# A change to a kernel

A Trainium2 kernel in raw Bass. Each change is traced through the code before it is run; then its result is given, and at the end why.

## The inputs

From the reference program:

~~~python
D_MODEL = 1024
BATCH = 1
SEQ = 512
DEPTH = 1
DEC_BATCH = 8
DEC_SEQ = 1
PAST_LEN = 2048
PAGE_SIZE = 128
EPS = 1e-6
POOL_WINDOWS = (2, 4, 8, 16)
N_POOL_GROUPS = len(POOL_WINDOWS)
D_POOL = D_MODEL
POOL_GROUP = D_POOL // N_POOL_GROUPS
POOL_HIST = max(POOL_WINDOWS) - 1
ATT_GROUPS = ((128, 1), (512, 4), (2048, 16))
N_ATT_GROUPS = len(ATT_GROUPS)
N_SLOTS = 8
HEAD_DIM = 64
N_HEADS = N_ATT_GROUPS * N_SLOTS
D_ATT = N_HEADS * HEAD_DIM
D_ATT_OUT = N_SLOTS * HEAD_DIM
D_FF = 2816
CONV_W = 3
D_IN = D_POOL + 3 * D_ATT + 2 * D_MODEL
IN_SPLITS = (D_POOL, D_POOL + D_ATT, D_POOL + 2 * D_ATT, D_POOL + 3 * D_ATT, D_POOL + 3 * D_ATT + D_MODEL)
kernel_name = 'hybrid_pool_dilated_attn_convffn_step'
_drawn_inputs = setup_inputs
def setup_inputs(seed: int = 0) -> dict:
    key = jax.random.key(seed)
    ks = jax.random.split(key, 28)
    f32 = jnp.float32
    def nrm(k, shape, s=1.0):
        return jax.random.normal(k, shape, f32) * s
    def gain(k):
        return 1.0 + nrm(k, (DEPTH, D_MODEL), 0.05)
    L = [min(win, PAST_LEN) for win, _ in ATT_GROUPS]
    return {
        'x_prompt': nrm(ks[0], (BATCH, SEQ, D_MODEL)),
        'x_sample': nrm(ks[1], (DEC_BATCH, DEC_SEQ, D_MODEL)),
        'c_prompt': nrm(ks[2], (BATCH, D_MODEL)),
        'c_sample': nrm(ks[3], (DEC_BATCH, D_MODEL)),
        'cache_k_w128': nrm(ks[4], (DEPTH, DEC_BATCH, L[0], N_SLOTS, HEAD_DIM)),
        'cache_v_w128': nrm(ks[5], (DEPTH, DEC_BATCH, L[0], N_SLOTS, HEAD_DIM)),
        'cache_k_w512': nrm(ks[6], (DEPTH, DEC_BATCH, L[1], N_SLOTS, HEAD_DIM)),
        'cache_v_w512': nrm(ks[7], (DEPTH, DEC_BATCH, L[1], N_SLOTS, HEAD_DIM)),
        'cache_k_w2048': nrm(ks[8], (DEPTH, DEC_BATCH, L[2], N_SLOTS, HEAD_DIM)),
        'cache_v_w2048': nrm(ks[9], (DEPTH, DEC_BATCH, L[2], N_SLOTS, HEAD_DIM)),
        'state_pool': nrm(ks[10], (DEPTH, DEC_BATCH, POOL_HIST, D_POOL)),
        'state_conv': nrm(ks[11], (DEPTH, DEC_BATCH, CONV_W - 1, 2 * D_FF)),
        'w_ada': nrm(ks[12], (DEPTH, D_MODEL, 6 * D_MODEL), 0.5 * D_MODEL ** -0.5),
        'b_ada': nrm(ks[13], (DEPTH, 6 * D_MODEL), 0.01),
        'g_pre_mix': gain(ks[14]),
        'g_post_mix': gain(ks[15]),
        'g_pre_ffn': gain(ks[16]),
        'g_post_ffn': gain(ks[17]),
        'w_in': nrm(ks[18], (DEPTH, D_MODEL, D_IN), D_MODEL ** -0.5),
        'w_pool_map': nrm(ks[19], (DEPTH, N_POOL_GROUPS, POOL_GROUP, POOL_GROUP), POOL_GROUP ** -0.5),
        'pool_scale': 1.0 + nrm(ks[20], (DEPTH, D_POOL), 0.1),
        'w_proj_pool': nrm(ks[21], (DEPTH, D_POOL, D_MODEL), D_POOL ** -0.5),
        'w_proj_att': nrm(ks[22], (DEPTH, D_ATT_OUT, D_MODEL), D_ATT_OUT ** -0.5),
        'w_out': nrm(ks[23], (DEPTH, D_MODEL, D_MODEL), D_MODEL ** -0.5),
        'w_up': nrm(ks[24], (DEPTH, D_MODEL, 2 * D_FF), D_MODEL ** -0.5),
        'w_conv': nrm(ks[25], (DEPTH, CONV_W, 2 * D_FF), CONV_W ** -0.5),
        'b_conv': nrm(ks[26], (DEPTH, 2 * D_FF), 0.01),
        'w_down': nrm(ks[27], (DEPTH, D_FF, D_MODEL), D_FF ** -0.5),
    }
def setup_inputs(seed=0):
    import zlib
    import numpy as np
    out = dict(_drawn_inputs(seed))
    spreads = {}
    factors = {'b_ada': 3.604, 'g_post_mix': 4.027, 'g_post_ffn': 4.133, 'b_conv': 8.0}
    for name, (base, spread) in spreads.items():
        noise = np.random.default_rng([zlib.crc32(name.encode()), seed]).standard_normal(out[name].shape)
        drawn = base * np.exp(spread * noise) if base else spread * noise
        out[name] = jnp.asarray(drawn.astype(out[name].dtype))
    for name, factor in factors.items():
        out[name] = (out[name] * factor).astype(out[name].dtype)
    return out
~~~

## The kernel

This version passes the check below. Parts that the changes do not touch are left out, as marked.

~~~python
from contextlib import ExitStack
import concourse.bass as bass
from concourse import mybir
F32 = mybir.dt.float32
F32R = mybir.dt.float32r
BF16 = mybir.dt.bfloat16
ALU = mybir.AluOpType
ACT = mybir.ActivationFunctionType
AX_X = mybir.AxisListType.X
P = 128
D = 1024
KT = D // P
TP = 512
NB = 8
TC = TP + NB
HALF = TC // 2
NS, HD = 8, 64
DA = NS * HD
DILS = (1, 4, 16)
NG = len(DILS)
WINS = tuple(P * d for d in DILS)
PAIRS = NS // 2
# ... lines 23 to 25 left out
FT = FF // P
# ... lines 27 to 34 left out
UW = BLK * P
# ... lines 36 to 38 left out
NU = 15
# ... lines 40 to 48 left out
SADA = 8
OADA = SADA + PAIRS
FIRST, MIDDLE = SADA // 2, OADA // 2
LATE = 12 - MIDDLE
UNITS = (
    [("pair", p, k) for p in range(PAIRS) for k in range(NU)] + [("map", m, 0) for m in range(2)] + [("pp", m, 0) for m in range(8)]
    + [("pa", m, 0) for m in range(4)] + [("out", m, 0) for m in range(8)] + [("up", i, h) for i in range(FT) for h in range(2)]
    + [("down", m, part) for m in range(8) for part in range(3)]
)
# ... lines 58 to 70 stand in the diff
        PLACE[n] = 2
    elif UNITS[n][0] != "map":
        PLACE[n] = 1 - PLACE[max(m for m in PLACE if PLACE[m] < 2)]
LAST = {n: max(m for m in PLACE if m < n and PLACE[m] == PLACE[n]) for n in PLACE if any(PLACE[m] == PLACE[n] for m in PLACE if m < n)}
LAST_ROWS = [(0, slice(0, D // 2)), (0, slice(D // 2, D)), (1, slice(0, D)), (2, slice(0, D)), (3, slice(0, D // 2)), (3, slice(D // 2, D))]
SPLITS = sorted(PLACE)
SPLIT = {n: i for i, n in enumerate(SPLITS)}
# ... lines 78 to 81 left out
def program(nc, ins, outs):
# ... lines 83 to 86 left out
    with ExitStack() as ctx:
        def sem(name):
            return ctx.enter_context(nc.semaphore(name))
        def psum(name, shape):
            return ctx.enter_context(nc.psum_tensor(name, shape, F32))
        top = [2048]
        def region(nbytes):
            at = top[0]
# ... lines 95 to 97 left out
        def put(name, shape, dt, at):
            return nc.alloc_sbuf_tensor_at(name, [P, *shape], dt, offset=at)
# ... lines 100 to 104 left out
        FULL = KT * TC * 4
        r_act = region(2 * FULL)
        act_hi, act_lo = put("act_hi", [KT, TC], F32R, r_act), put("act_lo", [KT, TC], F32R, r_act + FULL)
# ... lines 108 to 111 left out
        x_rows, xsT = put("x_rows", [4, D], F32, r_x), put("xsT", [KT, NB], F32, r_x + 4 * D * 4)
        raw = new("raw", [RAW, UW])
        w_hi = [new(f"w_hi{i}", [UW], F32R) for i in range(2)]
        w_lo = [new(f"w_lo{i}", [UW], F32R) for i in range(2)]
        r_ff = top[0]
        r_z = region(2 * FULL)
        thp, tha = put("thp", [KT, TC], F32, r_z), put("tha", [KT, TC], F32, r_z + FULL)
        xT = put("xT", [KT, TP], F32, r_z)
# ... lines 120 to 122 left out
        uT = put("uT", [KT, TC], F32, r_u)
        mix_hi, mix_lo = act_hi, act_lo
        mix_rows = put("mix_rows", [4, D], F32, r_u)
        r_att = region(9 * TC * 4)
        qkvT = put("qkvT", [9, TC], F32, r_att)
        r_o = region(2 * PAIRS * TC * 4)
        o_hi, o_lo = put("o_hi", [PAIRS, TC], F32R, r_o), put("o_lo", [PAIRS, TC], F32R, r_o + PAIRS * TC * 4)
        ada_rows = new("ada_rows", [4, P])
        r_ada = region(4 * UW * 4)
        vec_rows = put("vec_rows", [3, P], F32, r_ada)
        hist_rows = put("hist_rows", [D], F32, r_ada + 2048)
        AW = KT * 2 * P * 4
        r_more = top[0]
        vN = new("vN", [NG, 4, P])
# ... lines 137 to 143 stand in the diff
            return ada_raw[s if s < SADA else 2 if s == SADA else 8 + s % 2 if s < OADA else 10 + (s - OADA) % 8]
        r_s = top[0]
        w_hi.append(put("w_hi2", [UW], F32R, r_more))
        w_lo.append(put("w_lo2", [UW], F32R, r_more + UW * 4))
        w_hi.append(put("w_hi3", [UW], F32R, r_ada + 8192))
# ... lines 149 to 154 stand in the diff
        x_sq = put("x_sq", [2, D], F32, r_s)
        sq, ssq = put("sq", [2, TC], F32, r_s), put("ssq", [TC], F32, r_s + 2 * TC * 4)
        mixb, un = put("mixb", [2, TC], F32, r_s + 3 * TC * 4), put("un", [4, TP], F32, r_s + 3 * TC * 4)
# ... lines 158 to 170 left out
        eps = new("eps", [1])
# ... lines 172 to 179 left out
        small = new("small", [KT, NB])
        seed = new("seed", [14])
# ... lines 182 to 209 left out
        conv_rows = put("conv_rows", [2 * NB, P], F32, r_ada)
        cst = put("cst", [2, NB * 2 * FT], F32, r_ada + 8192)
        hu_rows = put("hu_rows", [CONV_TAIL, P], F32, r_cv)
        acc = [psum("acc0", [P, 2, 512]), psum("acc1", [P, 2, 512])]
        psS = psum("psS", [P, 1024])
        psT = psum("psT", [P, 1024])
        psA, psM, psE = psS[:, 256:384], psS[:, 768:896], psS[:, 928:992]
        psO = psT[:, 512:768]
        psA_first, psM_first = ([psS[:, at + P * i:at + P * (i + 1)] for i in range(2)] for at in (0, 512))
        psR = acc[0][:, 0, 400:400 + 4 + NB]
        psA_late = [psS[:, 512 * (c % 2):512 * (c % 2) + P] if c < LATE - 1 else psT[:, 512:512 + P] for c in range(LATE)]
        psM_late = [psT[:, P * (c % 2):P * (c % 2 + 1)] for c in range(LATE)]
        def sums_of(c):
            return psA_first[c % 2] if c < FIRST else psA if c < MIDDLE else psA_late[c - MIDDLE]
        def turned_of(c):
            x = psM_first[c % 2] if c < FIRST else psM if c < MIDDLE else psM_late[c - MIDDLE]
            return x.rearrange("p (a b c) -> p a b c", a=2, b=2)[:, :, :, 0:MC]
        def four_tiles(x, c):
# ... lines 228 to 233 stand in the diff
        def halves(x):
            return x.rearrange("p (a b) -> p a b", a=2)
        def by_class(x):
            return x.rearrange("p (r a i) -> p a i r", r=NR, a=2)
        def in_time(x):
            return x.rearrange("p a (i r) -> p a i r", r=NR)
        def blk(x, i):
            return x[:, i * P:(i + 1) * P]
        def cls(x, r):
            return x[:, r * (TC // NR):r * (TC // NR) + P]
        raw_full = [sem(f"raw_full{i}") for i in range(RAW)]
        ada_in = [sem(f"ada_in{i}") for i in range(8)]
        kS_full = [sem(f"kS_full{i}") for i in range(4)]
        vS_full = sem("vS_full")
        ada_done, ada_rowed, folded, ada_out = sem("ada_done"), sem("ada_rowed"), sem("folded"), sem("ada_out")
        q_full, pr_zeroed, pv_done = [sem(f"q_full{i}") for i in range(4)], sem("pr_zeroed"), sem("pv_done")
        masks_ready, o_rowed = sem("masks_ready"), sem("o_rowed")
        hi_ready, lo_ready = sem("hi_ready"), sem("lo_ready")
        unit_done, part_done = sem("unit_done"), sem("part_done")
        acc_free = [sem("acc_free0"), sem("acc_free1")]
        c_loaded, vec_loaded, hist_loaded, conv_loaded = (
            sem(x) for x in ("c_loaded", "vec_loaded", "hist_loaded", "conv_loaded"))
        x_loaded, x_summed = [sem(f"x_loaded{t}") for t in range(4)], sem("x_summed")
        pool_k, pool_step, pooled = sem("pool_constants"), sem("pool_step"), sem("pooled")
        dve_step = sem("dve_step")
        c_tanhed, c_ready, silu_turned, silu_out, vec_turned, vec_out = (
            sem(x) for x in ("c_tanhed", "c_ready", "silu_turned", "silu_out", "vec_turned", "vec_out"))
# ... lines 261 to 266 stand in the diff
        u_ready, act_ready, act_split, x_upd = sem("u_ready"), sem("act_ready"), sem("act_split"), sem("x_upd")
        us_hid, mix_out, mix_turned, rows_out = sem("us_hid"), sem("mix_out"), sem("mix_turned"), sem("rows_out")
        x_new_summed, xs_new_summed, xn_dve, xn_act, xn_turned, xn_taken = (
            sem(x) for x in ("x_new_summed", "xs_new_summed", "xn_dve", "xn_act", "xn_turned", "xn_taken"))
        ys_upd, hsc_ready = sem("ys_upd"), sem("hsc_ready")
        v_turned, k_turned, v_nat, k_nat = sem("v_turned"), sem("k_turned"), sem("v_nat"), sem("k_nat")
        v_out, k_out = [sem(f"v_out{g}") for g in range(NG)], [sem(f"k_out{i}") for i in range(2)]
        scored, maxed, expd, turned, copied, valued, o_taken = (
            sem(x) for x in ("scored", "maxed", "expd", "turned", "copied", "valued", "o_taken"))
        stat_moved, gap_ready, wgt_ready, share_ready, share_spread, o_joined, o_hid, o_lod = (
            sem(x) for x in ("stat_moved", "gap_ready", "wgt_ready", "share_ready", "share_spread", "o_joined", "o_hid", "o_lod"))
        smpT_ready, rows_turned, smp_ready, smp_stored, smp_back, new_rows = (
            sem(x) for x in ("smpT_ready", "rows_turned", "smp_ready", "smp_stored", "smp_back", "new_rows"))
        tail_turned, tail_ready, tail_stored = sem("tail_turned"), sem("tail_ready"), sem("tail_stored")
        pooled_split, mixed_hid, merged, merged_split = sem("pooled_split"), sem("mixed_hid"), sem("merged"), sem("merged_split")
        prod_done, score_sum, smp_in, smp_max, smp_exp = sem("prod_done"), sem("score_sum"), sem("smp_in"), sem("smp_max"), sem("smp_exp")
        o_new_ready, smp_turned, pr_ready, smp_summed, os_hid, os_lod = (
            sem(x) for x in ("o_new_ready", "smp_turned", "pr_ready", "smp_summed", "os_hid", "os_lod"))
        conv_used, conv_turned, ssqd = sem("conv_used"), sem("conv_turned"), sem("ssqd")
        tap1, taps, hu_tailed, gelud, gated, g_hid, g_lod = (
            sem(x) for x in ("tap1", "taps", "hu_tailed", "gelud", "gated", "g_hid", "g_lod"))
        hu_turned, hu_rowed, y_turned, ys_turned, y_ready, ys_ready, y_out = (
            sem(x) for x in ("hu_turned", "hu_rowed", "y_turned", "ys_turned", "y_ready", "ys_ready", "y_out"))
        silu_zeroed, copy_done, rows_done = sem("silu_zeroed"), sem("copy_done"), sem("rows_done")
        block = ctx.enter_context(nc.Block())
# ... lines 292 to 298 stand in the diff
                n = N[u]
                if n >= RAW and n - RAW in SPLIT:
                    sp.wait_ge(lo_ready, SPLIT[n - RAW] + 1)
                elif n >= RAW:
                    sp.wait_ge(unit_done, n - RAW + 1)
                sp.dma_start(raw[:, n % RAW, 0:unit_cols(n)].rearrange("p (k n) -> p k n", n=src.shape[-1]), src).then_inc(raw_full[n % RAW], 16)
# ... lines 305 to 314 stand in the diff
                    sp.wait_ge(hist_turned, 1)
                    sp.wait_ge(vec_turned, 1)
                if s == OADA:
                    sp.wait_ge(pv_done, 1)
                if s == OADA + 2:
                    done(sp, ("pa", 3, 0))
                if s == OADA + 4:
                    sp.wait_ge(merged, 8)
                if s == OADA + 6:
                    sp.wait_ge(merged_split, 8)
                if s >= OADA + 8:
                    sp.wait_ge(ada_done, s - 7)
                lo, hi = ADA[s // 2]
                src = tiles(w_ada)[:, s % 2 * 4:s % 2 * 4 + 4, :]
                if s < SADA:
                    for x, t in enumerate((lo, hi)):
                        sp.dma_start(ada_slot(s)[:, :, 2 * P * x:2 * P * x + 2 * P], src[:, :, t * P:(t + 2) * P]).then_inc(ada_in[s % 8], 16)
                else:
                    sp.dma_start(ada_slot(s)[:, :, :], src[:, :, lo * P:(lo + 4) * P]).then_inc(ada_in[s % 8], 16)
# ... lines 334 to 365 left out
            def pair_unit(n):
                _, p, k = UNITS[n]
                if k < 9:
                    g, part = divmod(k, 3)
                    at = p * P + (D + part * NG * DA + g * DA)
                elif k < 11:
                    at = p * 2 * P + (k - 9) * P
                else:
                    at = p * 2 * P + (D + 3 * NG * DA + (k - 11) // 2 * D + (k - 11) % 2 * P)
                unit(UNITS[n], block_of(w_in, at))
            ada_load(0)
# ... lines 377 to 383 stand in the diff
                g, h = divmod(i, 2)
                return caches[g][kv][0, 4 * h:4 * h + 4].rearrange("b (i e) s d -> i b e (s d)", e=DILS[g])[:, :, 0, :]
            def load_k(i):
                if i < 2:
                    sp.wait_ge(ada_done, OADA - 1 + i)
                if i == 2:
                    done(sp, ("map", 0, 0))
# ... lines 391 to 399 left out
            def beside(n):
                p, k = divmod(n, NU)
                if p < PAIRS:
# ... lines 403 to 420 left out
                    if p == PAIRS - 1 and k in (5, 8):
                        load_k((5, 8).index(k))
                if p and k == 0:
                    store_k(p - 1, 1)
                if p and k == 1:
# ... lines 426 to 432 stand in the diff
                beside(n)
            for i in range(2):
                unit(("map", i, 0), ins["w_pool_map"][0, 2 * i:2 * i + 2].rearrange("g (k p) n -> p (g k) n", p=P))
                beside(PAIRS * NU + i)
            def proj_pool(i):
                unit(("pp", i, 0), block_of(ins["w_proj_pool"][0], i * P))
            def proj_att(i):
                unit(("pa", i, 0), tiles(ins["w_proj_att"][0])[:, :, i * 2 * P:(i + 1) * 2 * P])
            def load_q(i):
                if i == 0:
                    for j in range(2):
                        sp.wait_ge(k_out[j], 16 * PAIRS * NG // 2)
                    for g in range(NG):
                        sp.wait_ge(v_out[g], 16 * PAIRS)
                if i == 1:
                    sp.wait_ge(o_taken, STEPS // 2 * PAIRS)
# ... lines 449 to 453 left out
                sp.dma_start(qS[i][:, :, :], scratch[g, 4 * h:4 * h + 4, :].unsqueeze(0).to_broadcast([P, 4, DA])).then_inc(q_full[i % 4], 16)
# ... lines 455 to 477 left out
            sp.wait_ge(o_lod, PAIRS)
# ... lines 479 to 537 left out
            for g in range(NG):
                sp.wait_ge(v_out[g], 16 * PAIRS)
        @block.gpsimd
        def _(pool):
# ... lines 542 to 602 left out
            for i in range(FT):
                for half in range(2):
                    evacuated(pool, ("up", i, half))
                    pool.tensor_copy(hu_tail[:, i + half * FT:i + half * FT + 1, :], he[half][i % 2][:, 2 + TP - 2:2 + TC].unsqueeze(1)).then_inc(hu_tailed, 1)
        @block.scalar
        def _(act):
            def split(n):
                if n not in SPLIT:
                    return
# ... lines 612 to 619 stand in the diff
            def of(s):
                return accv[SUM[s] % 2]
            act.wait_ge(c_loaded, 32)
            act.activation(c_tanh[0:MC, :], c_rows[0:MC, :], ACT.Tanh, scale=0.5).then_inc(c_tanhed, 1)
# ... lines 624 to 629 stand in the diff
                act.activation(xT[:, k0:k0 + 4, t * P:(t + 1) * P], psT[:, 512 * (i % 2):512 * (i % 2) + 512].rearrange("p (a b) -> p a b", a=4), ACT.Copy).then_inc(x_out, 1)
            act.wait_ge(xs_turned, 1)
            act.activation(xsT[:, :, :], acc[0][:, 1, 256:256 + KT * NB].rearrange("p (a b) -> p a b", a=KT), ACT.Copy).then_inc(xs_out, 1)
            act.wait_ge(vec_turned, 1)
            act.activation(vec[:, :], acc[1][:, 1, 0:3 * 88], ACT.Copy).then_inc(vec_out, 1)
            def root(n):
                c = slice(0, 5 if n == 1 else 4 + NB)
# ... lines 637 to 645 stand in the diff
                act.wait_ge(xr_ready, k + 1)
                act.activation(act_hi[:, k, 0:TP], uT[:, k, 0:TP], ACT.Identity, bias=mod[:, k, PROMPT:MC], scale=a_m[:, k, PROMPT:MC]).then_inc(act_ready, 1)
# ... lines 648 to 654 stand in the diff
                if t >= 2:
                    act.wait_ge(valued, t // 2)
                src, dst = (x.rearrange("p (h c n) -> p h c n", h=2, c=2)[:, :, 1 if j == 0 else 0:2, :] for x in (psT[:, 0:512], PT[:, t % 2, :]))
                act.activation(dst, src, ACT.Copy).then_inc(copied, 1)
# ... lines 659 to 668 left out
            def joined(p):
                act.wait_ge(o_joined, p + 1)
                act.activation(o_hi[:, p, 0:TP], oU[:, 0, :], ACT.Copy).then_inc(o_hid, 1)
            for p in range(PAIRS):
                for what, k in TURN:
                    s = ("pair", p, k)
                    if what == "unit":
# ... lines 676 to 680 left out
                        if k < 9 and k % 3 != 2:
                            scale = 0.125 if k % 3 == 0 else 1.0
                            if k < 3:
                                act.activation(halves(qkvT[:, k, :]), of(s), ACT.Copy, scale=scale).then_inc(free(s), 1)
                            else:
                                act.activation(by_class(qkvT[:, k, :]), in_time(of(s)), ACT.Copy, scale=scale).then_inc(free(s), 1)
# ... lines 687 to 693 stand in the diff
                        act.wait_ge(k_turned, i + 1)
                        if i >= 2:
                            act.wait_ge(k_out[i % 2], 16 * (i // 2))
                        w = 1 if k == 0 else 4
                        act.activation(kN[:, i % 2, 0:w, :].rearrange("p a b -> p (a b)"), psT[:, 512:512 + w * P], ACT.Copy).then_inc(k_nat, 1)
# ... lines 699 to 706 left out
            for pos, (what, m) in enumerate(MID):
                u = (what, m, 0)
                if pos == 1:
                    weights(PAIRS - 1)
                    act.wait_ge(rows_turned, 1)
                    act.activation(smp_rows[0:3 * NG * NB, :], psS[0:3 * NG * NB, 0:DA], ACT.Copy).then_inc(smp_ready, 1)
# ... lines 713 to 716 left out
                if what == "map":
                    for q in range(4):
# ... lines 719 to 723 left out
                        act.activation(halves(mix_hi[:, i, :]), of(("map", i)), ACT.Identity, scale=vec[:, 80 + i:81 + i]).then_inc(mixed_hid, 1)
# ... lines 725 to 730 left out
                def merged_hi(i):
                    act.wait_ge(merged, i + 1)
                    act.activation(act_hi[:, i, :], tha[:, i, :], ACT.Copy).then_inc(act_ready, 1)
                if (what, m) == ("pa", 0):
                    act.wait_ge(smp_summed, 1)
                    act.activation(o_hi[:, :, TP:TC], psT[:, 0:PAIRS * NB].rearrange("p (a b) -> p a b", a=PAIRS), ACT.Copy).then_inc(os_hid, 1)
# ... lines 737 to 746 left out
                if (what, m) == ("pp", 1):
                    act.wait_ge(tail_turned, 1)
                    act.activation(tail_rows[0:TAIL, :], psT[0:TAIL, :], ACT.Copy).then_inc(tail_ready, 1)
            def late_evac(c):
                act.wait_ge(ada_done, OADA + 2 * c + 2)
                act.wait_ge(folded, MIDDLE + c - 1)
                act.activation(ada_rows[:, c % 4, :], sums_of(MIDDLE + c), ACT.Copy).then_inc(ada_rowed, 1)
# ... lines 754 to 760 left out
            def last_rows(n, dst):
                act.wait_ge(mix_turned, n)
                act.activation(dst[:, :, 7 * P:], psX.rearrange("p (a b) -> p a b", a=4), ACT.Copy).then_inc(rows_out, 1)
# ... lines 764 to 796 left out
            for k in range(KT):
                a, b = a_f[:, k, PROMPT:MC], mod[:, 24 + k, PROMPT:MC]
                if k % 2 == 0:
                    act.wait_ge(xn_turned, k + 1)
                    act.activation(act_hi[:, k, 0:TP], psN[0], ACT.Identity, bias=b, scale=a).then_inc(act_ready, 1)
# ... lines 802 to 804 left out
                else:
                    act.wait_ge(u_ready, k // 2 + 1)
                    act.activation(act_hi[:, k, 0:TP], un[:, k % 4, :], ACT.Copy).then_inc(act_ready, 1)
                if k == 0:
                    act.wait_ge(us_ready, 5)
                    act.activation(act_hi[:, :, TP:TC], small[:, :, :], ACT.Copy).then_inc(us_hid, 1)
            split(N["up", 1, 0])
            for i in range(FT):
                m = i % 2
                for half in range(2):
# ... lines 815 to 822 left out
                    act.activation(halves(cv[half][m][:, :]), of(s), ACT.Identity, bias=bc, scale=w2).then_inc(free(s), 1)
# ... lines 824 to 835 left out
                act.activation(g_hi[:, i, :], gm[m][:, :], ACT.Copy).then_inc(g_hid, 1)
            for m in range(8):
# ... lines 838 to 845 left out
                if m == 5:
                    act.wait_ge(hu_turned, 1)
                    act.activation(hu_rows[0:2 * FT, 0:8, :].rearrange("p a b -> p (a b)"), psS[0:2 * FT, :], ACT.Copy).then_inc(hu_rowed, 1)
                    act.wait_ge(hu_turned, 2)
                    act.activation(hu_rows[0:2 * FT, 8:CONV_TAIL, :].rearrange("p a b -> p (a b)"), psT[0:2 * FT, 0:2 * P], ACT.Copy).then_inc(hu_rowed, 1)
# ... lines 851 to 853 left out
            act.activation(ys_rows[0:NB, :], psS[0:NB, :], ACT.Copy).then_inc(ys_ready, 1)
        @block.vector
        def _(dve):
            n = [0]
            def mark(ins_):
                n[0] += 1
                ins_.then_inc(dve_step, 1)
                return n[0]
            def mine():
                dve.wait_ge(dve_step, n[0])
            def split(n):
                if n not in SPLIT:
                    return
                dve.wait_ge(hi_ready, SPLIT[n] + 1)
                cols = unit_cols(n)
                if n in LAST:
# ... lines 870 to 878 stand in the diff
                    dve.wait_ge(folded, c - 1)
                dve.tensor_copy(ada_rows[:, c % 4, :], sums_of(c)).then_inc(ada_rowed, 1)
            def modulation(c):
# ... lines 882 to 884 left out
                dve.tensor_tensor(dst, turned_of(c), four_tiles(vec, c).unsqueeze(3).to_broadcast([P, 2, 2, MC]), ALU.add).then_inc(ada_out, 1)
# ... lines 886 to 890 left out
            dve.scalar_tensor_tensor(c_silu[0:MC, :], c_tanh[0:MC, :], 1.0, c_rows[0:MC, :], ALU.add, ALU.mult).then_inc(c_ready, 1)
# ... lines 892 to 907 left out
            for t in range(4):
                dve.wait_ge(x_loaded[t], 16)
                if t >= 2:
                    dve.wait_ge(x_summed, t - 1)
                dve.tensor_tensor_reduce(x_sq[:, t % 2, :], x_rows[:, t, :], x_rows[:, t, :], 1.0, 0.0, ALU.mult, ALU.add,
                                         x_sum[:, t:t + 1]).then_inc(x_summed, 1)
            dve.wait_ge(xs_loaded, 16)
            dve.wait_ge(x_summed, 3)
            dve.tensor_tensor_reduce(x_sq[0:NB, 0, :], xs_rows[0:NB, :], xs_rows[0:NB, :], 1.0, 0.0, ALU.mult, ALU.add, x_sum[0:NB, 4:5]).then_inc(x_summed, 1)
            def inverse_root(n):
                c = slice(0, 5 if n == 1 else 4 + NB)
                v, r0, h, r1 = nrm[:, 0, c], nrm[:, 2, c], nrm[:, 3, c], nrm[:, 5, c]
                if n == 1:
                    dve.wait_ge(x_summed, 5)
# ... lines 922 to 941 left out
            def lo_of(u, k, base):
                dve.wait_ge(act_ready, base + k + 1)
# ... lines 944 to 961 stand in the diff
                modulation(j)
                dve.wait_ge(ada_out, j + 1)
                gains(a_m, 2 * j, 2, 8, 48, 1.0).then_inc(gained, 1)
                dve.wait_ge(gained, j + 1)
                mark(dve.tensor_tensor(small[:, c, :], small[:, c, :], a_m[:, c, 0:NB], ALU.mult))
                mine()
                dve.tensor_tensor(uT[:, c, TP:TC], small[:, c, :], mod[:, c, 0:NB], ALU.add).then_inc(us_ready, 1)
# ... lines 969 to 986 stand in the diff
                    win = 2 ** (gi + 1)
                    at = gi // 2 * 512 + gi % 2 * 240
                    src = psT[:, at:at + 240].rearrange("p (k b t) -> p k b t", k=2, b=NB)[:, :, :, 16 - win:]
                    ins_ = dve.tensor_reduce(hist_sum[:, 2 * gi:2 * gi + 2, :], src, AX_X, ALU.add)
                ins_.then_inc(hist_ready, 1)
            def scored_steps(p, i):
# ... lines 993 to 996 left out
                for j in (2 * i, 2 * i + 1):
                    t, lo = p * STEPS + j, P if j == 0 else 0
                    m = mask[:, 2 * (j // 4):2 * (j // 4) + 2, :].rearrange("p a b -> p (a b)")
                    for h in range(2):
                        at = 512 * h + 256 * (j % 2)
# ... lines 1002 to 1006 left out
            def shares(p):
# ... lines 1008 to 1026 left out
                dve.tensor_tensor(share[:, :, :, :], wgt[:, :, :, :], rtotal[:, :, :].unsqueeze(1).to_broadcast([P, 2, 2, 4]), ALU.mult).then_inc(share_ready, 1)
# ... lines 1028 to 1038 left out
            for p in range(PAIRS):
                for what, k in TURN:
                    s = ("pair", p, k)
                    if what == "unit":
                        if k < 9 and k % 3 == 2:
                            done(dve, s)
                            if k == 2:
# ... lines 1046 to 1052 stand in the diff
                    elif what == "v":
                        i = p * NG + k
                        dve.wait_ge(v_turned, i + 1)
                        if p:
                            dve.wait_ge(v_out[k], 16 * p)
                        dve.tensor_copy(vN[:, k, :, :].rearrange("p a b -> p (a b)"), psT[:, 512:1024]).then_inc(v_nat, 1)
# ... lines 1059 to 1080 left out
            def sample_scores(i):
                g, h = divmod(i, 2)
                dve.wait_ge(prod_done, i + 1)
                if i == 0:
                    dve.wait_ge(o_lod, PAIRS)
# ... lines 1086 to 1112 left out
            def merge_lo(i):
                dve.wait_ge(act_ready, 8 + i + 1)
                dve.tensor_tensor(act_lo[:, i, :], tha[:, i, :], act_hi[:, i, :].bitcast(F32), ALU.subtract).then_inc(merged_split, 1)
            for pos, (what, m) in enumerate(MID):
                u = (what, m, 0)
                if what == "map":
                    for q in range(4):
                        i = 4 * m + q
                        dve.wait_ge(mixed_hid, i + 1)
                        dve.scalar_tensor_tensor(halves(mix_lo[:, i, :]), of(("map", i)), vec[:, 80 + i:81 + i], halves(mix_hi[:, i, :].bitcast(F32)),
                                                 ALU.mult, ALU.subtract).then_inc(free(("map", i)), 1)
# ... lines 1124 to 1140 left out
                    dve.scalar_tensor_tensor(v, v, 1.0, of(("pp", m)), ALU.add, ALU.mult).then_inc(free(("pp", m)), 1)
# ... lines 1142 to 1317 left out
        def _(pe):
# ... lines 1319 to 1334 left out
            def ready(u):
                pe.wait_ge(lo_ready, SPLIT[N[u]] + 1)
                return PLACE[N[u]]
            def take(s):
                if SUM[s] >= 2:
                    pe.wait_ge(acc_free[SUM[s] % 2], SUM[s] // 2)
# ... lines 1341 to 1353 left out
            def ada(s):
                c = s // 2
                pe.wait_ge(ada_in[s % 8], 16 * (s // 8 + 2))
                if s % 2 == 0 and FIRST <= c < MIDDLE:
                    first_bank_read()
                if s % 2 == 0 and 2 <= c < FIRST:
                    pe.wait_ge(ada_rowed, c - 1)
                for i in range(KT // 2):
                    k = s % 2 * 4 + i
                    for j in range(4):
                        ins_ = pe.matmul(sums_of(c)[32 * j:32 * j + 32, :], siluT[:, MC * k:MC * k + 32], ada_slot(s)[:, i, j * P:(j + 1) * P],
                                         start=k == 0, stop=k == KT - 1)
                ins_.then_inc(ada_done, 1)
                put_in["adas"] = c + 1
            def fold(c):
                pe.wait_ge(ada_rowed, c + 1)
                if c >= FIRST:
                    second_bank_read()
                elif c >= 2:
                    pe.wait_ge(ada_out, c - 1)
                pe.transpose(psM_first[c % 2] if c < FIRST else psM, ada_rows[:, c % 4, :], ident[:, :]).then_inc(folded, 1)
                put_in["folds"] = c + 1
            pe.wait_ge(pool_k, 1)
            pe.wait_ge(c_ready, 1)
            for k in range(KT):
                ins_ = pe.transpose(acc[1][:, 0, k * MC:(k + 1) * MC], c_silu[0:MC, k * P:(k + 1) * P], ident[0:MC, 0:MC])
            ins_.then_inc(silu_turned, 1)
# ... lines 1381 to 1384 left out
            def turn(n, b):
# ... lines 1386 to 1388 left out
                for t in range(4):
                    ins_ = pe.transpose(blk(psX, t), blk(b[:, n % 2, :], t), ident[:, :])
                ins_.then_inc(mix_turned, 1)
            def hi_pass(units, slots_, t, first, base, hidden):
                pe.wait_ge(act_ready, base + t + 1)
                pe.wait_ge(us_hid, hidden)
# ... lines 1395 to 1407 stand in the diff
            def busy(n):
                for _ in range(n):
                    pe.transpose(acc[1][:, 0, 0:P], ident[:, :], ident[:, :])
            def spread():
                pe.wait_ge(rooted, 1)
                for j in range(5):
                    ins_ = pe.transpose(psT[:, j * P:(j + 1) * P], nrm[:, 5, j:j + 1].to_broadcast([P, P]), ident[:, :])
                ins_.then_inc(rs_ready, 1)
            for i in range(8):
# ... lines 1417 to 1421 left out
                for k in range(4):
                    at = 512 * (i % 2) + k * P
# ... lines 1424 to 1426 left out
            for k in range(KT):
                ins_ = pe.transpose(acc[0][:, 1, 256 + k * NB:256 + (k + 1) * NB], xs_rows[0:NB, k * P:(k + 1) * P], ident[0:NB, 0:NB])
            ins_.then_inc(xs_turned, 1)
            pe.wait_ge(vec_loaded, 16 * 9)
            for i in range(3):
                ins_ = pe.transpose(acc[1][:, 1, 88 * i:88 * i + 88], vec_rows[0:88, i, :], ident[0:88, 0:88])
# ... lines 1433 to 1467 stand in the diff
                                        ident[0:NB * POOL_HIST, 0:NB * POOL_HIST])
                ins_.then_inc(hist_turned, 1)
            def scores(p, i):
                if i == 0:
                    evacuated(pe, ("pair", p, 0))
                    evacuated(pe, ("pair", p, 1))
# ... lines 1474 to 1478 left out
                for j in (2 * i, 2 * i + 1):
                    for c in range(1 if j < 4 else 2):
                        for h in range(2):
                            rows = slice(64 * h, 64 * h + 64)
                            at = 512 * h + 256 * (j % 2)
# ... lines 1484 to 1536 left out
            def spread_shares(p):
# ... lines 1538 to 1542 left out
                for g in range(2):
                    for b in range(4):
                        for h in range(2):
                            at = 512 * g + b * P
                            ins_ = pe.matmul(psT[64 * h:64 * h + 64, at:at + P], share[:, g, h, b:b + 1].to_broadcast([P, 64]), ident[:, :],
                                             start=True, stop=True)
                ins_.then_inc(share_spread, 1)
            for p in range(PAIRS):
# ... lines 1551 to 1557 stand in the diff
                        if p == 0 and k == 3:
                            turn_hist()
                    elif what == "v":
                        evacuated(pe, ("pair", p, 3 * k + 2))
# ... lines 1562 to 1612 left out
            def sample_values():
                pe.wait_ge(pr_ready, 1)
                pe.wait_ge(vS_full, 96)
                for g in range(NG):
                    for j in range(4):
                        for h in range(2):
                            rows = slice(64 * (j % 2) + 32 * h, 64 * (j % 2) + 32 * h + 32)
                            at = 32 - NS + 32 * (4 * h + j) - NS * j
# ... lines 1621 to 1630 left out
            for pos, (what, m) in enumerate(MID):
# ... lines 1632 to 1643 left out
                slot = ready((what, m, 0))
# ... lines 1645 to 1676 left out
            slots_ = []
# ... lines 1678 to 1704 left out
            for m in range(2, 8):
                slot = ready(("out", m, 0))
# ... lines 1707 to 1715 left out
                if m == 3:
                    pe.wait_ge(conv_loaded, 16)
                    for j in range(2):
                        for b in range(NB):
                            at = 512 * j + b * 2 * FT
# ... lines 1721 to 1758 left out
            two = [("up", 0, 0), ("up", 0, 1)]
            slots_ = []
# ... lines 1761 to 1773 left out
            for i in range(1, FT):
                for half in range(2):
                    s = ("up", i, half)
                    slot = ready(s)
# ... lines 1778 to 1785 left out
            for m in range(8):
                for part in range(3):
                    u = ("down", m, part)
                    slot = ready(u)
# ... lines 1790 to 1838 left out
~~~

## The check

Each version is built for the chip and then run in the instruction-level simulator with its race detector on. The run must end, and the outputs must be finite and agree with the reference within bounds. A version can fail by a data race, a semaphore race, a deadlock, NaN or inf, wrong values, a read of memory that it has not written, or a refusal by the build. The simulator fills memory that was never written with NaN and refuses most reads of bytes that still belong to an earlier tile. The race detector takes semaphore waits and drains, with what follows from them, as order. Queue order serves between TensorE's matmuls and transposes, except in the row-tile case below; on another engine it does not order a compute instruction's write after an earlier compute instruction's read, whatever the distance. It also counts as data races, when nothing orders them, two engines on one PSUM bank and 32-partition quadrant, reads included; two matmuls from different row tiles of one tiling mode into one bank and quadrant; and two Pool instructions in which different Q7 cores both read or both write the same 16 partitions, the cores being counted from each operand's start partition. A wait on an engine's compute instruction covers its earlier compute instructions. Most reads of SBUF or PSUM bytes last written under another tensor's name are refused, padding included.

## Change 1, to the kernel above

~~~diff
--- before.py
+++ after.py
@@ -58,13 +58,14 @@
 N = {u: n for n, u in enumerate(UNITS)}
 MID = [("map", 0), ("map", 1)] + [("pp", q) for q in range(8)] + [("pa", q) for q in range(4)]
 SUMS = (
-    [("pair", p, k) for p in range(PAIRS) for k in range(NU)] + [("map", i) for i in range(8)] + [("pp", i) for i in range(8)]
+    [("pair", p, k) for p in range(PAIRS) for k in range(NU) if (p, k) != (0, 2)] + [("map", i) for i in range(8)] + [("pp", i) for i in range(8)]
     + [("pa", i) for i in range(8)] + [("out", i) for i in range(8)] + [("up", i, h) for i in range(FT) for h in range(2)]
     + [("down", m) for m in range(8)]
 )
 SUM = {s: i for i, s in enumerate(SUMS)}
-PLACE = {0: 0, 1: 1, 2: 2}
-for n in range(3, len(UNITS)):
+THIRD = ("pair", 0, 2)
+PLACE = {0: 0, 1: 1, 2: 2, 3: 3}
+for n in range(4, len(UNITS)):
     if UNITS[n] == ("up", 0, 1):
         PLACE[n] = 3
     elif UNITS[n] == ("out", 2, 0):
@@ -137,7 +138,7 @@
         kN = new("kN", [2, 4, P])
         assert r_more + AW <= top[0]
         ada_raw = [put(f"ada_first{i}", [KT // 2, 4 * P], F32, at)
-                   for i, at in enumerate((r_act, r_act + AW, r_o, r_o + AW, r_att, r_att + AW, r_more, r_ada + AW))]
+                   for i, at in enumerate((r_act, r_act + AW, r_o, r_o + AW, r_att, r_att + AW, r_z + FULL, r_z + FULL + AW))]
         ada_raw += [put(f"ada_mid{i}", [KT // 2, 4 * P], F32, r_ada + AW * i) for i in range(2)]
         ada_raw += [put(f"ada_last{i}", [KT // 2, 4 * P], F32, at + AW * (i % 2)) for i, at in enumerate((r_att, r_att, r_o, r_o, r_z, r_z, r_z + FULL, r_z + FULL))]
         def ada_slot(s):
@@ -149,6 +150,7 @@
         w_lo.append(put("w_lo3", [UW], F32R, r_ada + 8192 + UW * 4))
         S = new("S", [2, 2, 256])
         PT = new("PT", [2, 512])
+        rs_kept = put("rs_kept", [TC], F32, top[0])
         oU = new("oU", [2, TP])
         mask = new("mask", [4, P], BF16)
         region(1600)
@@ -228,6 +230,9 @@
             lo, hi = ADA[c]
             return x[:, lo:lo + 2 * (hi - lo)].rearrange("p (a b) -> p a b", a=2)[:, :, 0:2]
         accv = [a[:, :, 0:HALF] for a in acc]
+        third = psT[:, :].rearrange("p (a b) -> p a b", a=2)[:, :, 0:HALF]
+        def sum_in(s):
+            return third if s == THIRD else accv[SUM[s] % 2]
         psX, psN = psT[:, 512:1024], [psS[:, 512:1024], psT[:, 0:512]]
         rs_p, rs_s1 = psT[:, 0:TP], psT[:, TP:TP + NB]
         rs_s = nrm[:, 5, 4:].unsqueeze(1).to_broadcast([P, KT, NB])
@@ -261,6 +266,7 @@
         xs_loaded = sem("xs_loaded")
         x_turned, x_out, xs_turned, xs_out, hist_turned, hist_ready = (
             sem(x) for x in ("x_turned", "x_out", "xs_turned", "xs_out", "hist_turned", "hist_ready"))
+        rs_out, third_free = sem("rs_out"), sem("third_free")
         squared, summed, mean_ready, std_ready, rooted, rs_ready = (
             sem(x) for x in ("squared", "summed", "mean_ready", "std_ready", "rooted", "rs_ready"))
         xr_ready, gained, us_ready = sem("xr_ready"), sem("gained"), sem("us_ready")
@@ -292,7 +298,10 @@
         def done(eng, u):
             eng.wait_ge(unit_done, N[u] + 1)
         def evacuated(eng, s):
-            eng.wait_ge(acc_free[SUM[s] % 2], SUM[s] // 2 + 1)
+            if s == THIRD:
+                eng.wait_ge(third_free, 1)
+            else:
+                eng.wait_ge(acc_free[SUM[s] % 2], SUM[s] // 2 + 1)
         @block.sync
         def _(sp):
             def unit(u, src):
@@ -305,10 +314,17 @@
             def block_of(w, at, cols=P):
                 return tiles(w)[:, :, at:at + cols]
             def ada_load(s):
+                if s == SADA - 2:
+                    sp.wait_ge(c_ready, 1)
+                    sp.wait_ge(xs_turned, 1)
+                    sp.wait_ge(x_summed, 5)
+                if s == SADA - 1:
+                    sp.wait_ge(c_ready, 1)
+                    sp.wait_ge(silu_turned, 1)
                 if s == SADA:
                     sp.wait_ge(ada_done, 3)
                 if s == SADA + 1:
-                    sp.wait_ge(ada_done, SADA)
+                    done(sp, ("pair", 0, 3))
                 if SADA + 2 <= s < OADA:
                     sp.wait_ge(ada_done, s - 1)
                 if s == SADA + 2:
@@ -377,7 +393,9 @@
             ada_load(1)
             pair_unit(0)
             pair_unit(1)
-            for s in range(2, SADA):
+            ada_load(2)
+            pair_unit(2)
+            for s in range(3, SADA):
                 ada_load(s)
             sp.wait_ge(ada_in[SADA - 2], 32)
             def cached(i, kv):
@@ -426,7 +444,7 @@
                     store_k(p - 1, 2)
                 if p and k == 2:
                     store_v(p - 1, 2)
-            for n in range(2, PAIRS * NU):
+            for n in range(3, PAIRS * NU):
                 pair_unit(n)
                 if n == 3:
                     sp.dma_start(hist_rows[0:NB * POOL_HIST, :], ins["state_pool"][0].rearrange("b t n -> (b t) n")).then_inc(hist_loaded, 16)
@@ -612,8 +630,6 @@
                 act.wait_ge(raw_full[n % RAW], 16 * (n // RAW + 1))
                 if n in LAST:
                     act.wait_ge(unit_done, LAST[n] + 1)
-                if n == 2:
-                    act.wait_ge(ada_done, SADA - 1)
                 act.activation(w_hi[PLACE[n]][:, 0:unit_cols(n)], raw[:, n % RAW, 0:unit_cols(n)], ACT.Copy).then_inc(hi_ready, 1)
             def free(s):
                 return acc_free[SUM[s] % 2]
@@ -624,6 +640,7 @@
             act.wait_ge(silu_turned, 1)
             act.activation(siluT[:, 0:KT * MC].rearrange("p (k c) -> p k c", k=KT), acc[1][:, 0, 0:KT * MC].rearrange("p (k c) -> p k c", k=KT),
                            ACT.Copy, scale=0.5).then_inc(silu_out, 1)
+            act.activation(seed[:, 12:13], eps[:, :], ACT.Sqrt)
             for i in range(8):
                 t, k0 = i // 2, i % 2 * 4
                 act.wait_ge(x_turned, i + 1)
@@ -637,9 +654,9 @@
                 act.wait_ge(mean_ready, n)
                 act.activation(nrm[:, 1, c], nrm[:, 0, c], ACT.Sqrt).then_inc(std_ready, 1)
             root(1)
+            act.wait_ge(rs_ready, 1)
+            act.activation(rs_kept[:, :], psT[:, 0:TC], ACT.Copy).then_inc(rs_out, 1)
             split(0)
-            split(1)
-            act.activation(seed[:, 12:13], eps[:, :], ACT.Tanh)
             for k in range(KT):
                 if k % 2 == 0:
                     act.wait_ge(gained, k // 2 + 1)
@@ -648,7 +665,11 @@
                 if k % 2 == 0:
                     act.wait_ge(us_ready, k // 2 + 1)
                     act.activation(act_hi[:, k:k + 2, TP:TC], uT[:, k:k + 2, TP:TC], ACT.Copy).then_inc(us_hid, 1)
-            split(2)
+                if k == 1:
+                    split(1)
+                    act.activation(seed[:, 10:11], eps[:, :], ACT.Tanh)
+                    split(2)
+            split(3)
             def turned_weights(p, j):
                 t = p * STEPS + j
                 act.wait_ge(turned, t + 1)
@@ -687,7 +708,7 @@
                         elif k >= 9:
                             dst = halves((uT, thp, tha)[(k - 9) // 2][:, 2 * p + (k - 9) % 2, :])
                             act.activation(dst, of(s), ACT.Copy if k < 11 else ACT.Tanh, scale=1.0 if k < 11 else 0.5).then_inc(free(s), 1)
-                        if N[s]:
+                        if N[s] >= 2:
                             split(SPLITS[N[s] + 2])
                     elif what == "k":
                         i = p * NG + k
@@ -870,9 +891,9 @@
                     dve.wait_ge(unit_done, LAST[n] + 1)
                 dve.tensor_tensor(w_lo[PLACE[n]][:, 0:cols], raw[:, n % RAW, 0:cols], w_hi[PLACE[n]][:, 0:cols].bitcast(F32), ALU.subtract).then_inc(lo_ready, 1)
             def free(s):
-                return acc_free[SUM[s] % 2]
+                return third_free if s == THIRD else acc_free[SUM[s] % 2]
             def of(s):
-                return accv[SUM[s] % 2]
+                return sum_in(s)
             def ada_evac(c):
                 dve.wait_ge(ada_done, 2 * c + 2)
                 if c >= 2:
@@ -944,18 +965,21 @@
                 mine()
                 dve.tensor_tensor(act_lo[:, k, 0:TP], u, act_hi[:, k, 0:TP].bitcast(F32), ALU.subtract).then_inc(act_split, 1)
             def normed(k):
-                dve.tensor_tensor(uT[:, k, 0:TP], xT[:, k, :], rs_p, ALU.mult).then_inc(xr_ready, 1)
+                if k == 2:
+                    dve.wait_ge(rs_out, 1)
+                dve.tensor_tensor(uT[:, k, 0:TP], xT[:, k, :], rs_kept[:, 0:TP] if k >= 2 else rs_p, ALU.mult).then_inc(xr_ready, 1)
             def modulated(k):
                 dve.wait_ge(xr_ready, k + 1)
                 mark(dve.tensor_scalar(xT[:, k, :], uT[:, k, 0:TP], a_m[:, k, PROMPT:MC], mod[:, k, PROMPT:MC], ALU.mult, ALU.add))
             inverse_root(1)
             dve.wait_ge(vec_out, 1)
-            ada_evac(0)
             dve.wait_ge(rs_ready, 1)
             dve.wait_ge(xs_out, 1)
             mark(dve.tensor_tensor(small[:, :, :], xsT[:, :, :], rs_s1.unsqueeze(1).to_broadcast([P, KT, NB]), ALU.mult))
             normed(0)
             normed(1)
+            normed(2)
+            ada_evac(0)
             mine()
             for j in range(4):
                 c = slice(2 * j, 2 * j + 2)
@@ -969,18 +993,20 @@
                 modulated(2 * j)
                 if j == 0:
                     split(0)
-                    split(1)
                 dve.wait_ge(us_hid, j + 1)
                 mark(dve.tensor_tensor(act_lo[:, c, TP:TC], uT[:, c, TP:TC], act_hi[:, c, TP:TC].bitcast(F32), ALU.subtract))
                 lo_of(xT[:, 2 * j, :], 2 * j, 0)
                 modulated(2 * j + 1)
+                lo_of(xT[:, 2 * j + 1, :], 2 * j + 1, 0)
+                if j == 0:
+                    split(1)
+                    split(2)
+                for k in (2 * j + 3, 2 * j + 4):
+                    if k < KT:
+                        normed(k)
                 if j < 3:
                     ada_evac(j + 1)
-                lo_of(xT[:, 2 * j + 1, :], 2 * j + 1, 0)
-                if j < 3:
-                    normed(2 * j + 2)
-                    normed(2 * j + 3)
-            split(2)
+            split(3)
             def sum_hist():
                 dve.wait_ge(hist_turned, 1)
                 for gi in range(4):
@@ -1046,7 +1072,7 @@
                                 dve.tensor_copy(halves(qkvT[:, k, :]), of(s)).then_inc(free(s), 1)
                             else:
                                 dve.tensor_copy(by_class(qkvT[:, k, :]), in_time(of(s))).then_inc(free(s), 1)
-                        if N[s]:
+                        if N[s] >= 2:
                             split(SPLITS[N[s] + 2])
                         if p == 0 and k == 3:
                             sum_hist()
@@ -1395,13 +1421,13 @@
                 for s, slot in zip(units, slots_):
                     for i, w in enumerate((w_hi, w_lo)):
                         for half in range(2):
-                            pe.matmul(acc[SUM[s] % 2][:, half, 0:HALF], blk(w[slot], t), act_hi[:, t, half * HALF:(half + 1) * HALF],
+                            pe.matmul(sum_in(s)[:, half, :], blk(w[slot], t), act_hi[:, t, half * HALF:(half + 1) * HALF],
                                       start=first and i == 0, stop=False)
             def lo_pass(units, slots_, t, last, base):
                 pe.wait_ge(act_split, base + t + 1)
                 for s, slot in zip(units, slots_):
                     for half in range(2):
-                        ins_ = pe.matmul(acc[SUM[s] % 2][:, half, 0:HALF], blk(w_hi[slot], t), act_lo[:, t, half * HALF:(half + 1) * HALF],
+                        ins_ = pe.matmul(sum_in(s)[:, half, :], blk(w_hi[slot], t), act_lo[:, t, half * HALF:(half + 1) * HALF],
                                          start=False, stop=last)
                     if last:
                         ins_.then_inc(unit_done, 1)
@@ -1433,35 +1459,47 @@
             ins_.then_inc(vec_turned, 1)
             pe.wait_ge(silu_out, 1)
             pe.wait_ge(silu_zeroed, 1)
-            busy(13)
+            busy(8)
             ada(0)
-            busy(14)
-            ada(1)
             pe.wait_ge(x_out, 8)
             spread()
+            busy(8)
+            ada(1)
+            busy(3)
             fold(0)
-            busy(30)
-            ada(2)
-            busy(18)
-            ada(3)
-            def first_units(t):
-                if t == 0:
+            busy(16)
+            def first_units(ks, t):
+                if t == 0 and 0 in ks:
                     pe.wait_ge(xs_out, 1)
                     pe.wait_ge(vec_out, 1)
-                two, slots_ = [("pair", 0, k) for k in range(2)], [ready(("pair", 0, k)) for k in range(2)]
-                hi_pass(two, slots_, t, t == 0, 0, t // 2 + 1)
-                lo_pass(two, slots_, t, t == KT - 1, 0)
+                if t == 0 and 2 in ks:
+                    pe.wait_ge(rs_out, 1)
+                    pe.wait_ge(xr_ready, 2)
+                units, slots_ = [("pair", 0, k) for k in ks], [ready(("pair", 0, k)) for k in ks]
+                hi_pass(units, slots_, t, t == 0, 0, t // 2 + 1)
+                lo_pass(units, slots_, t, t == KT - 1, 0)
+            first_units([0], 0)
+            first_units([0], 1)
+            ada(2)
+            first_units([1], 0)
+            first_units([1], 1)
+            first_units([2], 0)
+            ada(3)
+            first_units([2], 1)
+            fold(1)
             for j in range(1, 4):
-                first_units(2 * j - 2)
-                fold(j)
-                first_units(2 * j - 1)
+                first_units([0, 1], 2 * j)
+                first_units([0, 1], 2 * j + 1)
                 if j < 3:
                     ada(2 * j + 2)
                     ada(2 * j + 3)
-            first_units(6)
-            first_units(7)
+                first_units([2], 2 * j)
+                if j < 3:
+                    fold(j + 1)
+                first_units([2], 2 * j + 1)
             def turn_hist():
                 pe.wait_ge(hist_loaded, 16)
+                evacuated(pe, THIRD)
                 for k in range(KT):
                     at = (k % 4) * NB * POOL_HIST + 512 * (k // 4)
                     ins_ = pe.transpose(psT[:, at:at + NB * POOL_HIST], hist_rows[0:NB * POOL_HIST, k * P:(k + 1) * P],
@@ -1551,7 +1589,7 @@
                 for what, k in TURN:
                     s = ("pair", p, k)
                     if what == "unit":
-                        if p or k >= 2:
+                        if p or k >= 3:
                             slot = ready(s)
                             take(s)
                             blocks(s, slot, [(i, i) for i in range(KT)], act_hi, act_lo).then_inc(unit_done, 1)
~~~

### Trace

1. The hunks, in order.
   - SUMS loses ("pair",0,2), so later sums change parity. THIRD is named, and PLACE gains slot 3 for unit 3.
   - `ada_first` 6 and 7 move from r_more and r_ada+AW to r_z+FULL and r_z+FULL+AW.
   - `rs_kept` [TC] is put at `top[0]`, the place where `oU` comes next.
   - `third` is a view of both psT banks, 260 columns each. `sum_in` picks it.
   - New semaphores `rs_out` and `third_free`; `evacuated` branches on THIRD.
   - SP: waits for `ada_load(6)`, `(7)` and `(9)`; unit 2 is loaded earlier.
   - ACT: split(2)'s `ada_done` wait is removed, a Sqrt seed is added, the Tanh seed moves, psT is copied to `rs_kept`, and the splits are reordered.
   - DVE: `free` and `of` know THIRD, `normed` reads `rs_kept` from k=2, and `ada_evac(0)` comes later.
   - PE: passes use `sum_in`, the ada/spread/fold order changes, THIRD joins the first units, and `turn_hist` waits for THIRD.

2. Sums. ("pair",0,0) has SUM 0, (0,1) has 1 and (0,3) has 2. `take` for (0,3) waits `acc_free[0]` ≥ 1, which is given by the evacuation of (0,0). `SUM[THIRD]` would be a KeyError. Is it reached? On PE, THIRD goes only through `hi_pass`/`lo_pass` with `sum_in`, and `if p or k >= 3` skips its `take`. On DVE, `free` and `of` test THIRD first. ACT evacuates pair sums with `k % 3 != 2` or k ≥ 9, so k=2 is not its own. `evacuated` branches. No printed line indexes it.

3. Slots. Unit 3 goes to PLACE 3, `w_hi3` at r_ada+8192. `hist_rows` takes r_ada+2048 up to 6144, so it is clear of that. `ada_mid1` sits at r_ada+AW, and AW = 8·2·128·4 = 8192, so it overlaps `w_hi3`. Load s=9 now has `done(sp, ("pair", 0, 3))`, which covers the last reader of slot 3. The old slot 6 at r_more overlapped `w_hi2`, which explains the removed `ada_done` wait; with slot 6 moved, split(2) no longer needs it. The split index also holds: units 0 to 3 are split up front, and `N[s] >= 2` at N=2 splits `SPLITS[4]`.

4. Ada loads 6 and 7 at r_z+FULL. Those bytes are `tha`'s, and tenants of the x region may lie there, as the waits on `c_ready`, `xs_turned`, `x_summed` 5 and `silu_turned` suggest. Some placements are left out, so nothing is concluded. `tha` is written at k ≥ 13, after the ada matmuls, on the PE queue's order through `unit_done`.

5. Could the new PE order deadlock? The chain is as follows.
   - `spread` waits `rooted`, which needs `x_summed` 5 and ACT's `root(1)`; none needs ada.
   - DVE then passes `rs_ready`, runs normed(0..2) and `ada_evac(0)`, which needs `ada_done` 2, given by ada(0) and ada(1).
   - `fold(0)` needs `ada_rowed` 1. Modulation follows, then ACT's act_hi 0.
   - first_units([0],0) needs `lo_ready` 1 and first_units([0],1) needs `act_split` 2, both issued before DVE's split(1).
   - ACT runs split(1) and split(2) after k=1. DVE's splits wait `hi_ready` 2 and 3. PE's units 1 and 2 need `lo_ready` 2 and 3.
   - `ada_evac(1)` needs `ada_done` 4, from ada(3), which stands behind first_units([2],0); that needs `act_split` 1 and `rs_out`, both given earlier.
   - A middle trip, j=2: ada(6) and ada(7) precede fold(3), and `ada_evac(3)` needs `ada_done` 8. DVE's `lo_of` for k=5 comes before that evacuation, so first_units([0,1],5) is fed.

   No cycle appears in the printed lines.

6. Fold banks. psM_first lies in psS bank 1. fold(2) follows first_units([2],2), whose `act_ready` 3 comes after `modulation(1)` on DVE, so DVE's read there is finished. ada(2) to ada(3) write bank 0 after fold(0), which waited `ada_rowed` 1. ada(4) follows fold(1), which waited `ada_rowed` 2. Each cross-engine pair is ordered.

7. psT after `spread`. PE writes psT[:, 0:640], banks 0 and 1, and raises `rs_ready`. THIRD's first write waits `rs_out` 1 and `xr_ready` 2. `xr_ready` 2 covers normed(0) and normed(1) and, as earlier DVE work, the `small` product. PE is therefore ordered behind both readers.

8. Are the two readers ordered against each other? ACT does
   `act.wait_ge(rs_ready, 1)` then `act.activation(rs_kept[:, :], psT[:, 0:TC], ACT.Copy).then_inc(rs_out, 1)`.
   It reads columns 0 to 519: all of bank 0 and eight columns of bank 1, on 128 partitions.
   DVE does `dve.wait_ge(rs_ready, 1)`, `dve.wait_ge(xs_out, 1)`, the `small` product reading `rs_s1 = psT[:, 512:520]` (bank 1), then `normed(0)` and `normed(1)` reading `rs_p = psT[:, 0:512]` (bank 0).

9. Candidate orders. `if k == 2: dve.wait_ge(rs_out, 1)` comes only after the three DVE reads. `xs_out` is raised by ACT before `root(1)`, so it precedes the copy and orders nothing about it. `vec_out` is likewise earlier. On ACT, the queue before the copy holds `root(1)`, which waits `mean_ready`, and that precedes `rs_ready`. ACT's first `xr_ready` wait stands in the k loop, after the copy. Both engines are thus released by the same `rs_ready`, with no edge either way.

10. Does a read against a read count? The check counts two engines on one PSUM bank and quadrant, reads included. The Trainium skill's PSUM page says the same of ScalarE reading with VectorE reading: a collision even on disjoint columns. Here the same columns are read, and both start on one event: DVE's `small` product meets the copy's bank, then normed(0), 512 columns of bank 0, against the 520-column copy. In the old text ACT did not touch psT between `rs_ready` and DVE's last `rs_p` read, so the conflict is new.

11. Remaining places. `turn_hist` writes psT after `evacuated(pe, THIRD)`, so DVE's read is over. `rs_kept` shares bytes with `oU`; `rs_kept`'s last read is normed(7), long before pair 0 joins. ACT may read and DVE may read PSUM, so the operands are legal. Accumulating THIRD with `first` at t=0 clears both psT banks, and no other group stands in them until `turn_hist`.

12. Weighing: the sum, slot and queue bookkeeping closes on printed lines, and no cycle shows. The unordered ACT and DVE reads of psT after `rs_ready` are met early and do not depend on the schedule. The forecast is a data race on a PSUM bank.

Verdict before the run: it fails with a data race (chance of passing: 6 in 100).

### Result

The version failed with a data race.

~~~text
PsumBankConflict: PSUM bank conflict (core 0): DVE READ(psT) and the earlier Activation READ(psT) both use PSUM bank 7, partitions 0-31, and nothing orders them: the earlier instruction is Activation instruction #15 and engine DVE is only synchronized with Activation instructions through #14.
Prior Instruction I-1282 : ACT Activation wait:S[rs_ready]>=1 out=[dt.float32@rs_kept_102_set:[[520, 128], [1, 520]]] in=[dt.float32@psT_set:[[1024, 128], [1, 520]], 0, 1, 0] func=ActivationFunctionType.Copy  update:S[rs_out]++1
Current Instruction I-2721 : DVE TensorTensor wait:S[xs_out]>=1 out=[dt.float32@small_144_set:[[64, 128], [1, 64]]] in=[dt.float32@xsT_55_set:[[64, 128], [1, 64]], dt.float32@psT_set+512:[[1024, 128], [0, 8], [1, 8]]] op=AluOpType.mult  update:S[dve_step]++1
~~~

## Trying a fix

Steps 8 and 9 found this. ACT instruction #15 is the `rs_kept` copy, and the DVE instruction is the `small` product. Their shared bank 7 is psT's second. The copy needs a wait on `xr_ready` 2, which also covers both `rs_p` reads.

~~~diff
--- before.py
+++ after.py
@@ -656,4 +656,5 @@
             root(1)
             act.wait_ge(rs_ready, 1)
+            act.wait_ge(xr_ready, 2)
             act.activation(rs_kept[:, :], psT[:, 0:TC], ACT.Copy).then_inc(rs_out, 1)
             split(0)
~~~

`xr_ready` 2 comes from `normed(1)`, after all three DVE reads of psT and before DVE waits on `rs_out`, so the copy is ordered last without a cycle. The third increment follows `rs_out`, so it cannot race the new wait. PE still waits for both signals. Left-out placements under ada slots 6 and 7, and psT users before `turn_hist`, could hide a second fault. Chance of passing: 77 in 100.

The patched version failed with a data race.

~~~text
PsumBankConflict: PSUM bank conflict (core 0): Activation READ(acc0) and the earlier PE WRITE(acc0) both use PSUM bank 0, partitions 0-31, and nothing orders them: the earlier instruction is PE instruction #4830 and engine Activation is only synchronized with PE instructions through #4825. Two engines may not access one 2048-byte PSUM bank within the same 32-partition quadrant at the same time, reads included and whether or not their bytes overlap (here partitions 0-127 on PE and 0-127 on Activation): the bank is one single-ported RAM per partition and the hardware does not arbitrate. On trn2 the NEFF runs to completion and NRT reports TRAINIUM_NC_ERROR_TYPE_PSUM_COLLISION (NRT_EXEC_COMPLETED_WITH_ERR, code 1004), a colliding read can return corrupted data and a colliding Activation or DVE write is mostly dropped; measured for every pairing of a PE write, an Activation read or write and a DVE read or write in one block, clean across quadrants and across banks. Order the two with a semaphore wait, or put them on different banks. (neuron-cc's scheduler fences such pairs, in a pass conc
~~~

### A second try, on top of the first

The first fault is gone; another that it hid now shows. ACT's read of acc0 follows PE #4830 on bank 0, but ACT is ordered only through #4825; the message is cut before the instructions. The kernel has uses of fixed banks besides alternating sums: `psR` lies in acc0 bank 0, `busy` writes acc1 bank 0. Dropping THIRD from SUMS takes 60 pair sums to 59: ("out", 7) moves from 91, acc1, to 90, acc0, `psR`'s bank. A `psR` write beside ACT's evacuation is likely the pair. The repair must restore every later parity. Moving `psR` alone would meet `busy`. THIRD therefore regains number 2 but stays in psT, and its evacuation supplies the second count of `acc_free[0]`. DVE first waits for ("pair", 0, 0), so that the two counts come in order.

~~~diff
--- before.py
+++ after.py
@@ -59,5 +59,5 @@
 MID = [("map", 0), ("map", 1)] + [("pp", q) for q in range(8)] + [("pa", q) for q in range(4)]
 SUMS = (
-    [("pair", p, k) for p in range(PAIRS) for k in range(NU) if (p, k) != (0, 2)] + [("map", i) for i in range(8)] + [("pp", i) for i in range(8)]
+    [("pair", p, k) for p in range(PAIRS) for k in range(NU)] + [("map", i) for i in range(8)] + [("pp", i) for i in range(8)]
     + [("pa", i) for i in range(8)] + [("out", i) for i in range(8)] + [("up", i, h) for i in range(FT) for h in range(2)]
     + [("down", m) for m in range(8)]
@@ -267,5 +267,5 @@
         x_turned, x_out, xs_turned, xs_out, hist_turned, hist_ready = (
             sem(x) for x in ("x_turned", "x_out", "xs_turned", "xs_out", "hist_turned", "hist_ready"))
-        rs_out, third_free = sem("rs_out"), sem("third_free")
+        rs_out = sem("rs_out")
         squared, summed, mean_ready, std_ready, rooted, rs_ready = (
             sem(x) for x in ("squared", "summed", "mean_ready", "std_ready", "rooted", "rs_ready"))
@@ -299,8 +299,5 @@
             eng.wait_ge(unit_done, N[u] + 1)
         def evacuated(eng, s):
-            if s == THIRD:
-                eng.wait_ge(third_free, 1)
-            else:
-                eng.wait_ge(acc_free[SUM[s] % 2], SUM[s] // 2 + 1)
+            eng.wait_ge(acc_free[SUM[s] % 2], SUM[s] // 2 + 1)
         @block.sync
         def _(sp):
@@ -893,5 +890,5 @@
                 dve.tensor_tensor(w_lo[PLACE[n]][:, 0:cols], raw[:, n % RAW, 0:cols], w_hi[PLACE[n]][:, 0:cols].bitcast(F32), ALU.subtract).then_inc(lo_ready, 1)
             def free(s):
-                return third_free if s == THIRD else acc_free[SUM[s] % 2]
+                return acc_free[SUM[s] % 2]
             def of(s):
                 return sum_in(s)
@@ -1071,4 +1068,6 @@
                             done(dve, s)
                             if k == 2:
+                                if s == THIRD:
+                                    evacuated(dve, ("pair", 0, 0))
                                 dve.tensor_copy(halves(qkvT[:, k, :]), of(s)).then_inc(free(s), 1)
                             else:
~~~

All sums regain their old numbers and banks, so the fixed uses meet the same tenants as before. Sum 4 waits for two counts of `acc_free[0]`, one from each evacuation, and the DVE wait orders them. ACT's first evacuation needs nothing behind that wait, so no cycle is expected. Left-out users of psT and the ada placements remain the risk. Chance of passing: 84 in 100.

The patched version passed the check.

The pass confirms that the ACT wait and the restored numbers close both conflicts; it does not confirm `psR` as the partner, a guess at left-out lines, and no chip run was made. "Must restore every later parity" and "would meet `busy`" are unproven: another bank for `psR` could also do. "All sums regain their old numbers and banks" is false of THIRD's bank, `psT`. The wait of sum 4, ("pair", 0, 4), in `take` now also counts THIRD's evacuation, although THIRD does not stand in `acc0`; PE already waits for that evacuation in `turn_hist`.

## Why change 1 failed

One rule decides the case. Two engines may not use one PSUM bank and quadrant unordered, even when both read; the messages and the Trainium skill's PSUM page both say so. Before the change only DVE read the spread values after `rs_ready`, so no second reader needed an order.

The second fault falls under the same rule, reached through numbering. A sum's accumulator follows from its place in `SUMS`, while `psR` and the target of `busy` name a bank outright. Taking one entry out flips the accumulator of every later sum against those fixed tenants. Which instructions collided is not shown; a write of `psR` beside the evacuation of a late sum is likely, and the restored numbering that passed is consistent with it.

A chip would likely be harmed by the first fault: one semaphore releases both readers, and by that page overlapping reads raise `PSUM_COLLISION` and mostly return wrong data. That was not run.

The trace in hindsight. Steps 8 to 10 decided the first fault; step 10 names the `small` product against the copy, the pair that the message reports. The trace missed the second. Step 2 followed the parity shift only as far as (0,3), and step 12's claim that the sum bookkeeping closes was not shown: `psR` stays fixed in `acc[0]` while the later sums change accumulators. Comparing each fixed use of `acc0` and `acc1` with the new parities would have raised the question on printed lines. Step 4 leaves the placement of the first ada slots open, and step 11 takes the distance between `rs_kept` and `oU` without showing the writer of `oU`; the patched version keeps both, and the simulator accepts them.

To carry over. When a change adds a copy out of a PSUM bank on one engine while another engine still reads that bank, check that a semaphore wait orders the two reads wherever they share a 32-partition quadrant: a shared release by the producer does not order one against the other. When it also drops an entry from a numbering that alternates between banks, check every later entry against the uses that name a bank outright.
